# A change to a kernel

A Trainium2 kernel in raw Bass. Each change is traced through the code before it is run; then its result is given, and at the end why.

## The inputs

From the reference program:

~~~python
D_MODEL = 1024
BATCH = 1
SEQ = 512
DEPTH = 2
DEC_BATCH = 8
DEC_SEQ = 1
PAST_LEN = 256
PAGE_SIZE = 128
N_EVEN = (DEPTH + 1) // 2
N_ODD = DEPTH // 2
H_A = 4
DK_A = 64
DV_A = 2 * DK_A
Q_BLOCK = 128
H_B = 4
DK_B = 64
DV_B = 128
MLSTM_CHUNK = 128
GATE_CAP = 15.0
D_RNN = 1280
N_BLK = 5
BW = D_RNN // N_BLK
CONV_W = 4
LRU_C = 8.0
D_FF = -(-8 * D_MODEL // (3 * 256)) * 256
ALPHA = (2.0 * DEPTH) ** 0.25
BETA = (8.0 * DEPTH) ** -0.25
ALIBI_SLOPES = np.array([2.0 ** (-8.0 * (h + 1) / H_A) for h in range(H_A)], np.float32)
EVEN_SIZES = [H_A * 2 * DK_A, H_A * 2 * DK_A, H_A * DV_A, H_B * DK_B, H_B * DK_B, H_B * DV_B, H_B * DV_B, H_B, H_B]
EVEN_SPLITS = np.cumsum(EVEN_SIZES)[:-1].tolist()
P_EVEN = sum(EVEN_SIZES)
D_MIX_EVEN = H_A * DV_A + H_B * DV_B
kernel_name = "hybrid_diffattn_mlstm_rglru_decoder_step"
~~~

The reference program's inputs, by name, type and shape:

~~~text
x_prompt: float32 [1, 512, 1024]
x_sample: float32 [8, 1, 1024]
cache_k: float32 [1, 20, 128, 4, 2, 64]
cache_v: float32 [1, 20, 128, 4, 128]
state_C: float32 [1, 8, 4, 128, 64]
state_n: float32 [1, 8, 4, 64]
state_m: float32 [1, 8, 4]
state_h: float32 [1, 8, 1280]
state_conv: float32 [1, 8, 3, 1280]
page_table: int32 [8, 2]
c_prompt: float32 [1, 1024]
c_sample: float32 [8, 1024]
w_ada: float32 [2, 1024, 6144]
b_ada: float32 [2, 6144]
ln_g: float32 [2, 2, 1024]
ln_b: float32 [2, 2, 1024]
w_in_even: float32 [1, 1024, 3080]
w_out_even: float32 [1, 1024, 1024]
lam: float32 [1, 4, 64]
attn_norm_g: float32 [1, 128]
mlstm_norm_g: float32 [1, 4, 128]
b_i: float32 [1, 4]
b_f: float32 [1, 4]
w_in_odd: float32 [1, 1024, 2560]
w_out_odd: float32 [1, 1280, 1024]
conv_w: float32 [1, 4, 1280]
conv_b: float32 [1, 1280]
w_a: float32 [1, 5, 256, 256]
b_a: float32 [1, 1280]
w_x: float32 [1, 5, 256, 256]
b_x: float32 [1, 1280]
lru_lambda: float32 [1, 1280]
w_ffn_in: float32 [2, 1024, 5632]
w_ffn_out: float32 [2, 2816, 1024]
~~~

## The kernel

This version passes the check below. Parts that the changes do not touch are left out, as marked.

~~~python
from contextlib import ExitStack
import math
import numpy as np
import concourse.bass as bass
from concourse import mybir
F32 = mybir.dt.float32
F32R = mybir.dt.float32r
I32 = mybir.dt.int32
ACT = mybir.ActivationFunctionType
ALU = mybir.AluOpType
AX = mybir.AxisListType
P = 128
# ... lines 13 to 15 left out
NS = 8
HALF = 256
HS = NS // 2
HT = HALF + HS
H = 4
DK = 64
DV = 128
DR = 1280
KR = DR // P
# ... lines 25 to 28 left out
NPG = 2
NPOOL = 20
E_COLS = 3072
# ... lines 32 to 35 left out
NRAW, NSPLIT, NGRP = 4, 2, 4
SLOT = 2048
STEPS, ADA_EARLY = 18, 6
C_ID, C_MASK, C_DIST, C_SEL, C_COMB, C_SLOPE, C_DROW, C_ADA = 0, 128, 640, 1152, 2176, 2240, 2241, 2498
C_SELV = 2507
C_END = 2571
# ... lines 42 to 64 left out
def plan():
    st, use, order = {}, {}, []
    def one(*keys):
        for key in keys:
            use[key] = one.g
            one.g += 1
    one.g = 0
# ... lines 72 to 76 left out
        st[name] = s
# ... lines 78 to 97 left out
    for s in range(STEPS):
# ... lines 99 to 107 left out
        one(("mod", ADA_EARLY + s))
        if s < 15:
            one(("S", s + 1))
        if 1 <= s < 17:
            one(("T", s - 1))
        one(("sel", ADA_EARLY + s - 1))
# ... lines 114 to 121 stand in the diff
    one(("lnm", 0), ("lnq", 0))
    def ffn(l):
        for hf in range(2):
            stage(f"fi{l}{hf}", 11, 8, 256, 2)
            stage(f"fo{l}{hf}", 8, 11, 128, 1)
        one(("lnm", 2 * l + 1), ("lnq", 2 * l + 1))
# ... lines 128 to 137 left out
def trunk(nc, a, o):
    st, use, order = plan()
# ... lines 140 to 158 left out
    with ExitStack() as ctx:
        def sb(name, shape, dt=F32):
            return ctx.enter_context(nc.sbuf_tensor(name, shape, dt))
        def sem(name):
            return ctx.enter_context(nc.semaphore(name))
# ... lines 164 to 167 left out
        cn = sb("cn", [P, C_END])
# ... lines 169 to 173 left out
        OT = sb("OT", [P, KR, 40])
        sp8 = sb("sp8", [P, 4, KR])
        bT = sb("bT", [P, 101])
        gA = sb("gA", [P, 1])
        neglam = sb("neglam", [P, 1])
        ones = sb("ones", [P, P])
        onesD = sb("onesD", [P, P])
        epsc = sb("epsc", [P, 1])
        stmp = sb("stmp", [P, 2, HS])
# ... lines 183 to 189 stand in the diff
        ident = cn[:, C_ID:C_ID + P]
        base = (nc.sbuf_base + 31) // 32 * 32 if not callable(nc.sbuf_base) else None
        HTB = 2 * HT * 4
# ... lines 193 to 198 stand in the diff
        O_L = 40 * HTB
        accS, accQ = at("accS", [P, 2, HT], O_L), at("accQ", [P, 2, HT], O_L + HTB)
        sqb = [at(f"sqb{i}", [P, 2, HT], O_L + (2 + i) * HTB) for i in range(2)]
        mu, tv, rstd = (at(n, [P, 2, HT], O_L + (2 + i) * HTB) for i, n in enumerate(["mu", "tv", "rstd"]))
        db = [at(f"db{i}", [P, 2, HT], O_L + (5 + i) * HTB) for i in range(2)]
        nb = [at(f"nb{i}", [P, 2, HT], O_L + (7 + i) * HTB) for i in range(2)]
# ... lines 205 to 211 left out
        proj = at("proj", [P, 24, 2, HT], 0)
        O_M = O_U
        def am(name, shape, off, dt=F32):
            n = 4
            for x in shape[1:]:
                n *= x
            assert O_M + off + n <= O_L + 12 * HTB, name
# ... lines 219 to 237 stand in the diff
        ktok = am("ktok", [P, 4, 512], 20480)
        Sb = [at(f"Sb{i}", [P, 2, 512], 8 * HTB + i * 4096) for i in range(2)]
        Wb = [am(f"Wb{i}", [P, 512], 44960 + i * 2048) for i in range(2)]
# ... lines 241 to 265 stand in the diff
        gT = at("gT", [P, KR, 2, HT], 0)
        rT = at("rT", [P, KR, 2, HT], 10 * HTB)
        xr = at("xr", [P, KR, 3 + SEQ], 10 * HTB)
        XH, XL = at("XH", [P, KR, 2, HT], 20 * HTB, F32R), at("XL", [P, KR, 2, HT], 30 * HTB, F32R)
        aT, qT = at("aT", [P, KR, 2, HT], 20 * HTB), at("qT", [P, KR, 2, HT], 30 * HTB)
        YH, YL = at("YH", [P, KR, 2, HT], 20 * HTB, F32R), at("YL", [P, KR, 2, HT], 30 * HTB, F32R)
# ... lines 272 to 280 left out
        raw_loaded = [sem(f"raw_loaded{i}") for i in range(NRAW)]
        hi_done, lo_done = sem("hi_done"), sem("lo_done")
        filled = sem("psum_filled")
        freed = [sem(f"psum_freed{i}") for i in range(NGRP)]
        consts_loaded, x_loaded, small_loaded = sem("consts_loaded"), sem("x_loaded"), sem("small_loaded")
        memset_done = sem("memset_done")
        silu_c, c_hi, c_lo = sem("silu_c"), sem("c_hi"), sem("c_lo")
        dve_step, act_step, pool_step = sem("dve_step"), sem("act_step"), sem("pool_step")
        d_ready, n_ready, u_ready = sem("d_ready"), sem("n_ready"), sem("u_ready")
        uhi_ready, ulo_ready, x_ready = sem("uhi_ready"), sem("ulo_ready"), sem("x_ready")
        z_ready, sq_ready, acc_step = sem("z_ready"), sem("sq_ready"), sem("acc_step")
        mu_ready, var_ready, sd_ready = sem("mu_ready"), sem("var_ready"), sem("sd_ready")
        sil_ready, h_ready, hhi_ready, hlo_ready = sem("sil_ready"), sem("h_ready"), sem("hhi_ready"), sem("hlo_ready")
        evac = sem("proj_evacuated")
        act_q, dve_q = sem("act_answer"), sem("dve_ask")
        exq, pxq = sem("score_arg_ready"), sem("score_exp_ready")
        pt_ready, cm_ready = sem("pt_ready"), sem("cm_ready")
        for_pe = sem("dve_for_pe")
# ... lines 299 to 306 stand in the diff
        for_store = sem("dve_for_store")
        stored = sem("stored")
        rm_sq, rm_sd, rm_in, mix_hi, mix_lo = sem("rms_sq"), sem("rms_sd"), sem("rms_in"), sem("mix_hi"), sem("mix_lo")
        mx_ready = sem("mixed_ready")
        xr_ready, cv0, cv_ready, xch, xcl = sem("xr_ready"), sem("conv_first"), sem("conv_ready"), sem("xc_hi"), sem("xc_lo")
        i_ready, ix_ready, a_ready, q_ready, sqrt_ready = sem("i_ready"), sem("ix_ready"), sem("a_ready"), sem("q_ready"), sem("sqrt_ready")
        y_ready, yhi_ready, ylo_ready = sem("y_ready"), sem("yhi_ready"), sem("ylo_ready")
        y_stored, c_loaded, rsq_used, rr_ready = sem("y_stored"), sem("c_loaded"), sem("rsq_used"), sem("rr_ready")
        out_ready = sem("out_ready")
        zero_ready = sem("history_zero")
        block = ctx.enter_context(nc.Block())
        def ps(g):
            return psum[g % NGRP]
        def wait_filled(eng, g):
            eng.wait_ge(filled, g + 1)
        def free(ins, g):
            ins.then_inc(freed[g % NGRP], 1)
        def chain(eng, s):
            n = [0]
            def link(ins):
                n[0] += 1
                ins.then_inc(s, 1)
                eng.wait_ge(s, n[0])
            return link
        landed = {}
        def settled(eng, s, n=1):
            landed[s] = landed.get(s, 0) + n
            eng.wait_ge(s, landed[s])
        def tok(t):
            return t[:, :, 0:HALF]
        def smpl(t):
            return t[:, :, HALF:HT]
# ... lines 339 to 356 left out
                return a["w_in_odd"][0].rearrange("(k p) (c m) -> c p k m", p=P, m=256)
            if n in ("wa", "wx"):
                w = a["w_a" if n == "wa" else "w_x"][0].rearrange("n r m -> (n r) m")
                return w.rearrange("(k p) (c m) -> c p k m", p=P, m=P)
            return a["w_out_odd"][0].rearrange("(k p) (c m) -> c p k m", p=P, m=P)
# ... lines 362 to 369 stand in the diff
                if b >= 2:
                    sp.wait_ge(k_used, b - 1)
                for g in range(NPG):
                    pg = page(b, g)
# ... lines 374 to 390 stand in the diff
        @block.sync
        def _(sp):
            def load(s, c, it=None):
                gc = s.c0 + c
                slot = gc % NRAW
                if gc >= NRAW:
                    sp.wait_ge(lo_done, gc - NRAW + 1 + (0 if it is None else it * NRAW))
                v = weight_view(s)
                if s.name[:2] == "fi":
                    src = v[bass.ds(c + it * NRAW, 1)].rearrange("a p k g m -> (a p) k g m") if it is not None else v[c]
                    dst = raw[slot][:].rearrange("p (k g m) -> p k g m", k=8, g=2)
                    for g in range(2):
                        sp.dma_start(dst[:, :, g], src[:, :, g]).then_inc(raw_loaded[slot], 16)
                else:
                    src = v[bass.ds(c + it * NRAW, 1)].rearrange("a p k m -> (a p) k m") if it is not None else v[c]
                    dst = raw[slot][:, 0:s.k * s.m].rearrange("p (k m) -> p k m", m=s.m)
                    kh = s.k // 2
                    sp.dma_start(dst[:, 0:kh], src[:, 0:kh]).then_inc(raw_loaded[slot], 16)
                    sp.dma_start(dst[:, kh:], src[:, kh:]).then_inc(raw_loaded[slot], 16)
            sp.dma_start(cn[:], a["consts"]).then_inc(consts_loaded, 16)
            sp.dma_start(xtok[:], a["x_prompt"][0].rearrange("(b p) d -> p b d", p=P)).then_inc(x_loaded, 16)
            for s in order:
                if s.name == "gate":
                    gc = s.c0
                    sp.wait_ge(lo_done, gc - NRAW + 1)
                    dst = raw[gc % NRAW][:, 0:64].rearrange("p (k g m) -> p k g m", k=8, g=2)
                    src = a["w_in_even"][0][:, E_COLS:E_COLS + 8].rearrange("(k p) (g m) -> p k g m", p=P, g=2)
                    for g in range(2):
                        sp.dma_start(dst[:, :, g], src[:, :, g]).then_inc(raw_loaded[gc % NRAW], 16)
# ... lines 420 to 433 left out
            for tb in range(4):
                sp.wait_ge(out_ready, 3 + tb)
                sp.dma_start(o["y_prompt"][0][tb * P:(tb + 1) * P], ytok[tb][:]).then_inc(y_stored, 16)
            sp.wait_ge(out_ready, 7)
            sp.dma_start(o["y_sample"].rearrange("b t d -> (b t) d"), ysamp[0:NS]).then_inc(y_stored, 16)
            sp.wait_ge(y_stored, 16 * 5)
        @block.gpsimd
        def _(pool):
# ... lines 442 to 446 left out
            pool.memset(epsc[:], EPS).then_inc(memset_done, 1)
            settled(pool, memset_done)
            n = [0]
            def small(dst, src):
                pool.dma_start(dst, src).then_inc(small_loaded, 16)
# ... lines 452 to 469 left out
            def store(dst, src):
                pool.dma_start(dst, src).then_inc(stored, 16)
                stores[0] += 1
# ... lines 473 to 478 left out
            pool.wait_ge(for_store, 1)
            store(o["m_prompt"][0, 0].rearrange("(h e) -> h e", e=1), rowc[0:4, 1, SEQ - 1:SEQ])
            pool.wait_ge(stored, 16 * stores[0])
# ... lines 482 to 492 left out
            pool.wait_ge(for_store, 2)
            store(o["C_prompt"][0, 0].rearrange("h v k -> v h k"), Cst[:])
            store(o["n_prompt"][0].rearrange("a h k -> a (h k)"), nst[0:1].rearrange("p h k -> p (h k)"))
            pool.wait_ge(stored, 16 * stores[0])
            pool.wait_ge(for_store, 3)
            pool.memset(np8[:], 0.0).then_inc(region_p, 1)
            settled(pool, region_p)
            pool.dma_start(np8[0:NS, 0:256], a["state_n"][0].rearrange("b h k -> b (h k)")).then_inc(state_n_loaded, 16)
# ... lines 501 to 510 stand in the diff
                if r == 0:
                    pool.wait_ge(stored, 16 * mid_stores)
                for t in range(KD):
                    pool.wait_ge(z_ready, 8 * r + t + 1)
                    k = 16 * r + 2 * t
# ... lines 516 to 529 left out
            def ln_center(r):
                pool.wait_ge(mu_ready, r + 1)
                for t in range(KD):
                    if t >= 2:
                        pool.wait_ge(n_ready, 8 * r + t - 1)
                    pool.tensor_tensor(db[t % 2][:], xT[:, t], mu[:], ALU.subtract).then_inc(d_ready, 1)
# ... lines 536 to 549 left out
            pool.wait_ge(stored, 16 * stores[0])
        def middle_act(act, link, hi):
            act.wait_ge(evac, 24)
            nc.scalar.activation(proj[:, 20:24], proj[:, 20:24], ACT.Sigmoid).then_inc(act_q, 1)
# ... lines 554 to 558 left out
            nc.scalar.activation(rows[0:4, 0], ps(g)[0:4, :, 0:HT], ACT.Tanh, scale=1.0 / 15.0,
                                 bias=sml[0:4, 8:9]).then_inc(act_q, 1)
# ... lines 561 to 565 left out
            nc.scalar.activation(rows[0:4, 2], rows[0:4, 2], ACT.Ln, bias=1.0).then_inc(act_q, 1)
# ... lines 567 to 582 left out
            def unit_exp(u):
                n = (u % 4 + 1) * P
                act.wait_ge(pb_ready, u + 1)
                for j in range(2):
                    ins = nc.scalar.activation(Sb[u % 2][:, j, 0:n], Sb[u % 2][:, j, 0:n], ACT.Exp,
                                               bias=st8[u % 2][:, j:j + 1], accum_out=st8[u % 2][:, 2 + j:3 + j])
                    ins.then_inc(smax_ready, 1)
                    settled(act, smax_ready)
            def head_rows(h):
# ... lines 592 to 594 left out
                if h >= 2:
                    act.wait_ge(for_pe, h + 2)
# ... lines 597 to 599 left out
            def head_state_weights(h):
                nc.scalar.activation(ncT[:], cmB[h % 2][:, 0, SEQ - 1:SEQ], ACT.Copy, scale=-1.0).then_inc(cm_ready, 1)
                settled(act, cm_ready)
                if h >= 1:
                    act.wait_ge(for_pe, h + 3)
                nc.scalar.activation(wl[:], acol[:, :, h], ACT.Exp, bias=ncT[:]).then_inc(cm_ready, 1)
                settled(act, cm_ready)
            def decay(k):
# ... lines 608 to 610 left out
                nc.scalar.activation(Ex[k % 2][:, 0:n], Ex[k % 2][:, 0:n], ACT.Exp, scale=-1.0,
                                     bias=acol[:, quarter, h:h + 1]).then_inc(pxq, 1)
# ... lines 613 to 621 left out
            act.wait_ge(for_store, 1)
            for s_ in range(STEPS):
# ... lines 624 to 627 left out
                    unit_exp(s_)
                    decay(s_)
                if s_ >= 1:
                    hi(ada.c0 + ADA_EARLY + s_ + 1)
                if 1 <= s_ < 17:
                    unit_wT(s_ - 1)
# ... lines 634 to 639 stand in the diff
            nc.scalar.activation(sm8[0:NS, 24:28], sm8[0:NS, 0:4], ACT.Exp, scale=-1.0).then_inc(act_q, 1)
            settled(act, act_q)
            act.wait_ge(dve_q, 6)
# ... lines 643 to 660 stand in the diff
                    act.wait_ge(freed[g % NGRP], g // NGRP + 1)
                else:
                    act.wait_ge(mx_ready, t - 3)
                nc.scalar.activation(MH[:, t], mxb[t % 2][:], ACT.Identity).then_inc(mix_hi, 1)
                settled(act, mix_hi)
        def cm_sem(ins):
# ... lines 667 to 670 left out
        def _(act):
            link = chain(act, act_step)
            def hi(c):
# ... lines 674 to 679 left out
                if s.name == "gate":
                    src = raw[c % NRAW][:, 0:64].rearrange("p (k g m) -> p k g m", k=8, g=2)
                    dst = whi[c % 2][:, 0:1024].rearrange("p (k g m) -> p k g m", k=8, m=32)[:, :, 0:2, 0:4]
# ... lines 683 to 700 left out
            nc.scalar.activation(cH[:, :, 0:9], ps(use["tc"])[:, 0, 0:72].rearrange("p (k c) -> p k c", c=9),
                                 ACT.Identity).then_inc(c_hi, 1)
# ... lines 703 to 712 left out
            nc.scalar.activation(sp8[:, 1], sp8[:, 1], ACT.Ln, bias=1.0).then_inc(act_q, 1)
            settled(act, act_q)
            def split_u(q):
                r = q - 1
                for t in range(KD):
                    if r >= 0:
                        act.wait_ge(n_ready, 8 * r + t + 1)
                        lt = lnT if r == 3 else lnA
                        nc.scalar.activation(xT[:, t], nb[t % 2][:], ACT.Identity, scale=lt[:, t, r:r + 1],
                                             bias=lt[:, t, 4 + r:5 + r]).then_inc(x_ready, 1)
                        settled(act, x_ready)
                    if q < 4:
                        act.wait_ge(u_ready, 8 * q + t + 1)
                        nc.scalar.activation(UH[:, t], ub[t % 2][:], ACT.Identity).then_inc(uhi_ready, 1)
                        settled(act, uhi_ready)
            def squares(r, t):
# ... lines 729 to 731 left out
                nc.scalar.activation(sqb[t % 2][:], xT[:, t], ACT.Square).then_inc(sq_ready, 1)
                settled(act, sq_ready)
            def ln_sqrt(r):
                act.wait_ge(var_ready, r + 1)
                nc.scalar.activation(tv[:], tv[:], ACT.Sqrt).then_inc(sd_ready, 1)
                settled(act, sd_ready)
            def ffn(l):
                for hf in range(2):
                    s = st[f"fi{l}{hf}"]
                    for c in range(s.n):
# ... lines 742 to 751 left out
                        if l == 1 and hf == 0 and c == 0:
                            act.wait_ge(stored, 16 * count["rows_stored"])
                        nc.scalar.activation(HH[:, c], hb[c % 2][:], ACT.Identity).then_inc(hhi_ready, 1)
# ... lines 755 to 758 left out
                        if hf == 1 and c >= 1:
                            squares(2 * l + 1, c - 1)
                squares(2 * l + 1, KD - 1)
                ln_sqrt(2 * l + 1)
            split_u(0)
            for c in range(12):
# ... lines 765 to 770 stand in the diff
                    squares(0, 2 * c - 2)
                    squares(0, 2 * c - 1)
            squares(0, 6)
            squares(0, 7)
            ln_sqrt(0)
# ... lines 776 to 779 left out
            for c in range(s.n):
                hi(s.c0 + c + 2)
                for m in range(2):
# ... lines 783 to 788 left out
                    else:
                        t -= KR
                        act.wait_ge(xr_ready, t + 1)
                        nc.scalar.activation(tok(xc[:, t]), xr[:, t, 0:SEQ].rearrange("p (a b) -> p a b", a=2),
                                             ACT.Identity, scale=OT[:, t, 32:33],
                                             bias=OT[:, t, 36:37]).then_inc(cv0, 1)
                        settled(act, cv0)
            for t in range(KR):
                act.wait_ge(cv_ready, 1)
                nc.scalar.activation(XH[:, t], xc[:, t], ACT.Identity).then_inc(xch, 1)
                settled(act, xch)
            for w, col in (("wa", 37), ("wx", 38)):
                s = st[w]
                for c in range(2):
                    for b in range(5):
# ... lines 804 to 806 left out
                        if w == "wa":
                            if g == s.g0:
                                act.wait_ge(for_store, 8)
# ... lines 810 to 820 left out
            act.wait_ge(xcl, KR)
            act.wait_ge(ix_ready, KR)
            act.wait_ge(freed[(st["wx"].g0 + 9) % NGRP], (st["wx"].g0 + 9) // NGRP + 1)
            for t in range(KR):
# ... lines 825 to 828 left out
                nc.scalar.activation(isb[t % 2][:], aT[:, t], ACT.Square).then_inc(a_ready, 1)
                settled(act, a_ready)
            for t in range(KR):
                act.wait_ge(q_ready, t + 1)
                nc.scalar.activation(qT[:, t], qT[:, t], ACT.Sqrt).then_inc(sqrt_ready, 1)
                settled(act, sqrt_ready)
            for t in range(KR):
                act.wait_ge(y_ready, t + 1)
                nc.scalar.activation(YH[:, t], ysb[t % 2][:], ACT.Identity).then_inc(yhi_ready, 1)
# ... lines 838 to 848 left out
        def middle_dve(dve, link, lo, modulation_rows, select, modulation_sums):
            v = nc.vector
            v.tensor_copy(smp[:, 0:20].rearrange("p t (a b) -> p t a b", a=2), proj[:, 0:20, :, HALF:HT]).then_inc(for_pe, 1)
            settled(dve, for_pe)
            v.tensor_scalar(sml[0:4, 8:9], bgi[0:4, 0:1], 1.0 / 15.0, None, ALU.mult).then_inc(dve_q, 1)
# ... lines 854 to 879 left out
            v.tensor_copy(rows[0:4, 5, 0, 8:16].rearrange("p (a b) -> p a b", a=2), smpl(x_f)).then_inc(for_pe, 1)
# ... lines 881 to 895 left out
            v.memset(sml[:, 10:11], 0.0).then_inc(for_store, 1)
# ... lines 897 to 936 left out
            def state_keys(h):
# ... lines 938 to 940 left out
                v.tensor_tensor(kw[:], bkv[:, :, 512 + h * DK:512 + (h + 1) * DK],
                                wl[:].unsqueeze(2).broadcast_to([P, 4, DK]), ALU.mult).then_inc(pt_ready, 1)
                settled(dve, pt_ready)
            def head_end(h):
# ... lines 945 to 958 left out
                v.memset(sml[:, 10:11], 0.0).then_inc(for_pe, 1)
# ... lines 960 to 981 left out
            v.memset(sml[:, 10:11], 0.0).then_inc(for_store, 1)
            settled(dve, for_store)
            v.memset(sml[:, 10:11], 0.0).then_inc(region_q, 1)
            settled(dve, region_q)
            v.memset(sml[:, 10:11], 0.0).then_inc(for_store, 1)
# ... lines 987 to 989 left out
            for i, key in enumerate(("stokA", "stokB")):
                g = use[key]
                wait_filled(dve, g)
                free(v.tensor_copy(stok[0:NS, i * 1024:(i + 1) * 1024], ps(g)[0:NS].rearrange("p a b -> p (a b)")), g)
                dve.wait_ge(freed[g % NGRP], g // NGRP + 1)
# ... lines 995 to 1016 stand in the diff
            link(v.tensor_reduce(sm8[0:NS, 44:48], np8[0:NS, 256:512].rearrange("p (r d) -> p r d", d=DK), AX.X, ALU.add))
            sel8 = cn[0:NS, C_SEL:C_SEL + 1024].rearrange("p (b m) -> p b m", b=8)
            link(v.tensor_tensor(s8[0:NS, 0:64].rearrange("p (b r) -> p b r", b=8), sel8[:, :, 0:8],
                                 sm8[0:NS, 40:48].unsqueeze(1).broadcast_to([NS, 8, 8]), ALU.mult))
# ... lines 1021 to 1026 stand in the diff
            link(v.tensor_tensor(sm8[0:NS, 16:20], ig, sm8[0:NS, 0:4], ALU.subtract))
            v.tensor_tensor(sm8[0:NS, 20:24], sm8[0:NS, 4:8], sm8[0:NS, 0:4], ALU.subtract).then_inc(dve_q, 1)
            settled(dve, dve_q)
            q_, k_ = stok[0:NS, 1536:1792], stok[0:NS, 1792:2048]
            link(v.tensor_tensor(np8[0:NS, 256:512], q_, k_, ALU.mult))
            link(v.tensor_reduce(sm8[0:NS, 28:32], np8[0:NS, 256:512].rearrange("p (h k) -> p h k", h=H), AX.X, ALU.add))
# ... lines 1033 to 1052 left out
            v.memset(sml[:, 10:11], 0.0).then_inc(for_store, 1)
            settled(dve, for_store)
            v.memset(sml[:, 10:11], 0.0).then_inc(for_pe, 1)
# ... lines 1056 to 1064 left out
            v.tensor_scalar(t32[0:64, 0, 0:1], t32[0:64, 0, 2:3], -1.0, None, ALU.mult).then_inc(dve_q, 1)
# ... lines 1066 to 1068 left out
            v.tensor_scalar(Pq[0:64], Pq[0:64], t32[0:64, 0, 3:4], None, ALU.mult).then_inc(for_pe, 1)
# ... lines 1070 to 1072 left out
            v.tensor_copy(wTs[:], ps(g)[:, 0, 0:96].rearrange("p (a b) -> p a b", a=3)).then_inc(for_pe, 1)
            settled(dve, for_pe)
            dve.wait_ge(for_pe, 11)
            free(v.tensor_copy(sml[0:1, 11:12], ps(g)[0:1, 0, 0:1]), g)
            dve.wait_ge(freed[g % NGRP], g // NGRP + 1)
            def hb_view(x):
# ... lines 1079 to 1084 stand in the diff
                                 t32[:, 0].rearrange("p (h b) -> p h b", h=H), ALU.add))
            free(v.tensor_copy(sml[0:1, 11:12], ps(g)[0:1, 0, 0:1]), g)
            dve.wait_ge(freed[g % NGRP], g // NGRP + 1)
            link(v.tensor_copy(proj[:, 0:4, :, HALF:HT], t32[:, 1].rearrange("p (h a b) -> p h a b", h=H, a=2)))
            g = use["pk"]
            wait_filled(dve, g)
# ... lines 1091 to 1093 left out
            bv = smp[:, 16:20].rearrange("p h b -> p b h")
            tt = t32[:].rearrange("p a (b h) -> p a b h", h=H)
            link(v.tensor_tensor(tt[:, 0], bv, pks[:, :, 8:12], ALU.mult))
            link(v.tensor_tensor(tt[:, 1], CqS[:], pks[:, :, 12:16], ALU.mult))
            link(v.tensor_tensor(tt[:, 0], tt[:, 0], tt[:, 1], ALU.add))
            for hf in range(2):
# ... lines 1100 to 1118 stand in the diff
                v.tensor_tensor(ML[:, t], mxb[t % 2][:], MH[:, t].bitcast(F32), ALU.subtract).then_inc(mix_lo, 1)
                settled(dve, mix_lo)
            for t in range(8):
                g = use[("rb", t)]
                wait_filled(dve, g)
                src = proj[:, t] if t < 4 else proj[:, 12 + t]
# ... lines 1125 to 1127 left out
                if t >= 4:
                    v.tensor_tensor(mxb[t % 2][:], mxb[t % 2][:], proj[:, 16 + t], ALU.mult).then_inc(mx_ready, 1)
# ... lines 1130 to 1134 left out
        def _(dve):
            link = chain(dve, dve_step)
            v = nc.vector
            def lo(c):
# ... lines 1139 to 1142 left out
                if s.name == "gate":
                    src = raw[c % NRAW][:, 0:64].rearrange("p (k g m) -> p k g m", k=8, g=2)
# ... lines 1145 to 1161 left out
            v.memset(sml[:, 1:2], 0.0).then_inc(c_lo, 1)
# ... lines 1163 to 1171 left out
            def setup_dve():
# ... lines 1173 to 1207 left out
                v.tensor_scalar(lamr[0:1, 261:262], lamr[0:1, 260:261], -LAM_INIT, None, ALU.add).then_inc(for_pe, 1)
# ... lines 1209 to 1249 left out
            def make_u(q):
                r = q - 1
                def low(t):
                    dve.wait_ge(uhi_ready, 8 * q + t + 1)
                    v.tensor_tensor(UL[:, t], ub[t % 2][:], UH[:, t].bitcast(F32), ALU.subtract).then_inc(ulo_ready, 1)
# ... lines 1255 to 1448 left out
            v.tensor_copy(xsm[:].rearrange("p k (a b) -> p k a b", a=2), xT[:, :, :, HALF:HT]).then_inc(for_pe, 1)
            settled(dve, for_pe)
            for tb in range(4):
# ... lines 1452 to 1456 left out
                v.memset(sml[:, 7:8], 0.0).then_inc(out_ready, 1)
# ... lines 1458 to 1462 left out
        def middle_pe(pe, begin, done, mod_products, mod_select):
# ... lines 1464 to 1488 left out
            pe.wait_ge(for_pe, 3)
# ... lines 1490 to 1498 left out
            def head_rows(h):
                g = use[("bc", h)]
                begin(g)
                sel = cn[0:4, C_SEL + h * P:C_SEL + (h + 1) * P]
# ... lines 1503 to 1584 left out
            mod_select(ada, 23)
            pe.wait_ge(for_store, 3)
            for key, tiles in (("stokA", list(range(8))), ("stokB", [8, 9, 10, 11, 12, 13, 14, 15])):
                g = use[key]
                begin(g)
                for i, t in enumerate(tiles):
# ... lines 1591 to 1602 stand in the diff
            for pg in range(NPG):
                T.transpose(ps(g)[0:64, 0, pg * P:(pg + 1) * P], Sc[:, pg], ident)
            done(T.matmul(ps(g)[0:64, 1, 0:1], s8[0:NS, 0:64], ones[0:NS, 0:1], start=True, stop=True))
            g = use["wT"]
            begin(g)
            pe.wait_ge(for_pe, 10)
            for pg in range(NPG):
                T.matmul(ps(g)[:, 0, pg * 32:(pg + 1) * 32], Pq[0:64, pg * P:(pg + 1) * P], Comb[0:64], start=True, stop=True)
            done(T.matmul(ps(g)[:, 0, 64:96], Pq[0:64, 256:257].broadcast_to([64, P]), Comb[0:64], start=True, stop=True))
            g = use["pvs"]
# ... lines 1613 to 1626 stand in the diff
            pe.wait_ge(for_pe, 9)
            for b in range(NS):
# ... lines 1629 to 1651 stand in the diff
            T = nc.tensor
            def begin(g, it=None, per=0):
                if g >= NGRP:
                    pe.wait_ge(freed[g % NGRP], g // NGRP if it is None else g // NGRP + it * per)
            def done(ins):
                ins.then_inc(filled, 1)
            def products(s, c, xh, xl, it=None):
                gc = s.c0 + c
                pe.wait_ge(lo_done, gc + 1 if it is None else gc + 1 + it * NRAW)
# ... lines 1661 to 1711 left out
            def setup_pe():
# ... lines 1713 to 1726 left out
                pe.wait_ge(for_pe, 1)
                done(T.matmul(ps(use["lam"])[:, 0, 0:1], ones[0:1, :], lamr[0:1, 261:262], start=True, stop=True))
            def mod_products(s, c, it=None):
                gc = s.c0 + c
                pe.wait_ge(lo_done, gc + 1 if it is None else gc + 1 + it * NRAW)
# ... lines 1732 to 1738 left out
            def mod_select(s, c, it=None):
# ... lines 1740 to 1742 left out
                pe.wait_ge(freed[gm % NGRP], gm // NGRP + 1 if it is None else gm // NGRP + 1 + it * 2)
# ... lines 1744 to 1779 left out
            pe.wait_ge(xcl, KR)
# ... lines 1781 to 1831 left out
    arrays, ins = {}, {}
# ... lines 1833 to 1835 left out
        ins[name] = nc.dram_tensor(f"in_{name}", arr.shape, mybir.dt.from_np(arr.dtype), kind="ExternalInput").ap()
# ... lines 1837 to 1840 left out
~~~

## The check

Each version is built for the chip and then run in the instruction-level simulator with its race detector on. The run must end, and the outputs must be finite and agree with the reference within bounds. A version can fail by a data race, a semaphore race, a deadlock, NaN or inf, wrong values, a read of memory that it has not written, or a refusal by the build. The simulator fills memory that was never written with NaN and refuses most reads of bytes that still belong to an earlier tile.

## Change 1, to the kernel above

~~~diff
--- before.py
+++ after.py
@@ -114,8 +114,7 @@
     one(("sel", 23), "stokA", "stokB")
     for b in range(NS):
         one(("qb", b))
-    one("st", "wT", "pvs", "pk")
-    one("rms")
+    one("rms", "st", "wT", "pvs", "pk", "rmsS")
     for t in range(8):
         one(("rb", t))
     stage("eout", 4, 8, 256, 2)
@@ -183,7 +182,6 @@
         sml = sb("sml", [P, 64])
         psig = sb("psig", [P, 1])
         xrS = sb("xrS", [P, KR, NS])
-        tS = sb("tS", [P, 2, KR, NS])
         pgt = sb("pgt", [P, 16], I32)
         mpv = sb("mpv", [P, H])
         bgi = sb("bgi", [P, 2])
@@ -193,6 +191,9 @@
         cH = nc.alloc_sbuf_tensor_at("cH", [P, KD, 18], F32R, offset=base)
         OS = nc.alloc_sbuf_tensor_at("OS", [P, KR, 20], F32, offset=base)
         base += KR * 20 * 4
+        smp = nc.alloc_sbuf_tensor_at("smp", [P, 20, NS], F32, offset=base)
+        tS = nc.alloc_sbuf_tensor_at("tS", [P, 2, KR, NS], F32, offset=base)
+        base += 20 * NS * 4
         def at(name, shape, off, dt=F32):
             return nc.alloc_sbuf_tensor_at(name, shape, dt, offset=base + off)
         O_U = 24 * HTB
@@ -219,19 +220,18 @@
             return at(name, shape, O_M + off, dt)
         vtok = am("vtok", [P, 4, 512], 0)
         bkv = am("bkv", [P, 4, 768], 8192)
-        stok = am("stok", [P, 2048], 20480)
-        smp = am("smp", [P, 24, NS], 28672)
+        stok = am("stok", [P, 2048], 8192)
         rowc = am("rowc", [P, 2, SEQ], 29440)
         acol = am("acol", [P, 4, H], 33536)
         gst = sml[:, 16:24]
         ncT = am("ncT", [P, 1], 33632)
         wl = am("wl", [P, 4], 33664)
         kw = am("kw", [P, 4, DK], 33696)
-        Cst = am("Cst", [P, H, DK], 34720)
-        nst = am("nst", [P, H, DK], 35744)
+        Cst = am("Cst", [P, H, DK], 53024)
+        nst = am("nst", [P, H, DK], 54048)
         cmB = [am(f"cmB{i}", [P, 2, 512], 36768 + i * 4096) for i in range(2)]
         PTall = am("PT", [P, 1280], 20480)
-        Ex = [am("Ex0", [P, 512], 25600), am("Ex1", [P, 512], 53152)]
+        Ex = [am("Ex0", [P, 512], 25600), am("Ex1", [P, 512], 34720)]
         pt_off = [0, 512, 896, 1152]
         PT = [PTall[:, pt_off[i]:pt_off[i] + 512 - i * P] for i in range(4)]
         rows = am("rows", [P, 6, 2, HT], 36768)
@@ -241,25 +241,33 @@
         wTb = [am(f"wTb{i}", [P, 512], 49056 + i * 2048) for i in range(2)]
         st8 = [am(f"st8{i}", [P, 8], 55200 + i * 32) for i in range(2)]
         modrow = am("modrow", [P, 2, 256], 56192)
+        rsq = [at(f"rsq{i}", [P, 2, HT], (4 + i) * HTB) for i in range(2)]
+        selr = at("selr", [P, NS * P], 6 * HTB + 4 * 4096, F32R)
         Kp = [am(f"Kp{i}", [P, NPG, 512], i * 4096) for i in range(2)]
-        Vp = [am(f"Vp{i}", [P, NPG, 512], 8192 + i * 4096) for i in range(3)]
-        kbc = am("kbc", [P, NS, 256], 29440)
-        prod = am("prod", [P, NPG, 512], 37632)
-        Sc = am("Sc", [P, NPG, 64], 41728)
-        Pq = am("Pq", [P, 257], 42240)
-        s8 = am("s8", [P, 64], 43296)
-        CqS = am("CqS", [P, NS, H], 44320)
-        wTs = am("wTs", [P, 3, 32], 44448)
-        pks = am("pks", [P, NS, 16], 44832)
-        Comb = am("Comb", [P, 32], 45344)
-        sm8 = am("sm8", [P, 96], 45472)
-        np8 = am("np8", [P, 512], 45856)
-        t32 = am("t32", [P, 2, 32], 44064)
-        Cs = am("Cs", [P, NS, 256], 47968)
+        stoks = am("stok_split", [P, 2, 1024], 16384, F32R)
+        Vp = [at(f"Vp{i}", [P, NPG, 512], 6 * HTB + i * 4096) for i in range(4)]
+        Vp += [am(f"Vp{4 + i}", [P, NPG, 512], i * 4096) for i in range(2)]
+        Vp += [am(f"Vp{6 + i}", [P, NPG, 512], 16384 + i * 4096) for i in range(2)]
+        qbc = am("qbc", [P, NS, 256], 24576)
+        rmb = [am(f"rmb{i}", [P, 2, HT], 24576 + i * HTB) for i in range(2)]
+        kbc = am("kbc", [P, NS, 256], 33280)
+        Cs = am("Cs", [P, NS, 256], 41472)
+        O_S = 49664
+        Sc = am("Sc", [P, NPG, 64], O_S)
+        Pq = am("Pq", [P, 257], O_S + 512)
+        s8 = am("s8", [P, 64], O_S + 1568)
+        CqS = am("CqS", [P, NS, H], O_S + 1824)
+        wTs = am("wTs", [P, 3, 32], O_S + 1952)
+        pks = am("pks", [P, NS, 16], O_S + 2336)
+        Comb = am("Comb", [P, 32], O_S + 2848)
+        sm8 = am("sm8", [P, 96], O_S + 2976)
+        np8 = am("np8", [P, 512], O_S + 3360)
+        t32 = am("t32", [P, 2, 32], O_S + 5408)
+        cfac = am("cfac", [P, 2, 32], O_S + 5664)
+        rsS = am("rsS", [P, 8, 2, HS], O_S + 5920)
         MH, ML = at("MH", [P, 8, 2, HT], O_U, F32R), at("ML", [P, 8, 2, HT], O_U + 8 * HTB, F32R)
-        rmb = [at(f"rmb{i}", [P, 2, HT], O_L + (4 + i) * HTB) for i in range(2)]
-        rsq = [at(f"rsq{i}", [P, 2, HT], O_L + (6 + i) * HTB) for i in range(2)]
-        mxb = [at(f"mxb{i}", [P, 2, HT], O_L + (8 + i) * HTB) for i in range(2)]
+        rrh, rrl = at("rrh", [P, 2, HT], 6 * HTB, F32R), at("rrl", [P, 2, HT], 7 * HTB, F32R)
+        mxb = [at(f"mxb{i}", [P, 2, HT], (8 + i) * HTB) for i in range(2)]
         HH, HL = at("HH", [P, KH, 2, HT], 0, F32R), at("HL", [P, KH, 2, HT], 11 * HTB, F32R)
         silb = [at(f"silb{i}", [P, 2, HT], O_L + (5 + i) * HTB) for i in range(2)]
         hb = [at(f"hb{i}", [P, 2, HT], O_L + (7 + i) * HTB) for i in range(2)]
@@ -299,8 +307,10 @@
         pb_ready, w_ready = sem("p_ready"), sem("w_ready")
         smax_ready = sem("smax_ready")
         past_k = [sem(f"past_k{i}") for i in range(2)]
-        past_v = [sem(f"past_v{i}") for i in range(3)]
-        k_used, v_used = sem("past_k_used"), sem("past_v_used")
+        past_v = [sem(f"past_v{i}") for i in range(NS)]
+        k_used = sem("past_k_used")
+        tok_hi, tok_lo, kq_ready, cq_ready = sem("tokens_hi"), sem("tokens_lo"), sem("kq_ready"), sem("cq_ready")
+        rr_hi = sem("rr_hi")
         state_loaded, region_q = sem("state_loaded"), sem("region_free")
         state_n_loaded = sem("state_n_loaded")
         region_p = sem("prompt_states_stored")
@@ -362,8 +372,6 @@
         def past(sp):
             sp.wait_ge(small_loaded, 16 * N_SMALL)
             sp.wait_ge(region_q, 1)
-            sp.dma_start(Cs[:], a["state_C"][0].rearrange("b h v k -> v (b h) k")).then_inc(state_loaded, 16)
-            pages = [None] * 16
             def page(b, g):
                 return sp.value_load(pgt[0:1, 2 * b + g:2 * b + g + 1], min_val=0, max_val=NPOOL - 1)
             def load_k(b):
@@ -374,17 +382,20 @@
                     src = a["cache_k"][0][bass.ds(pg, 1)].rearrange("a p h j d -> (a p) (h j d)")
                     sp.dma_start(Kp[b % 2][:, g], src).then_inc(past_k[b % 2], 16)
             def load_v(b):
-                if b >= 3:
-                    sp.wait_ge(v_used, b - 2)
+                if b >= 4:
+                    sp.wait_ge(k_used, 7 if b == 4 else 8)
                 for g in range(NPG):
                     pg = page(b, g)
                     src = a["cache_v"][0][bass.ds(pg, 1)].rearrange("a p h d -> (a p) (h d)")
-                    sp.dma_start(Vp[b % 3][:, g], src).then_inc(past_v[b % 3], 16)
-            for b in range(NS):
+                    sp.dma_start(Vp[b][:, g], src).then_inc(past_v[b], 16)
+            load_k(0)
+            load_k(1)
+            sp.dma_start(Cs[:], a["state_C"][0].rearrange("b h v k -> v (b h) k")).then_inc(state_loaded, 16)
+            for b in range(2, NS):
                 load_k(b)
-                if b < 3:
-                    load_v(b)
-            for b in range(3, NS):
+                if b < 6:
+                    load_v(b - 2)
+            for b in range(4, NS):
                 load_v(b)
         N_SMALL = 15
         count = {}
@@ -501,10 +512,21 @@
             pool.wait_ge(for_store, 5)
             store(o["k_sample"][0].rearrange("b t h j d -> (b t) (h j d)"), stok[0:NS, 512:1024])
             store(o["v_sample"][0].rearrange("b t h d -> (b t) (h d)"), stok[0:NS, 1024:1536])
+            pool.wait_ge(state_loaded, 16)
+            for b in range(NS):
+                pool.wait_ge(kq_ready, 2 * b + 1)
+                pool.tensor_tensor(qbc[:, b], qbc[:, b], Cs[:, b], ALU.mult).then_inc(cq_ready, 1)
+                settled(pool, cq_ready)
             pool.wait_ge(for_store, 6)
             store(o["m_sample"][0], sm8[0:NS, 0:4])
             store(o["n_sample"][0].rearrange("b h k -> b (h k)"), np8[0:NS, 256:512])
             pool.wait_ge(for_store, 7)
+            C4 = Cs[:].rearrange("p b (h k) -> p (b h) k", h=H)
+            K4 = kbc[:].rearrange("p b (h k) -> p (b h) k", h=H)
+            pool.wait_ge(kq_ready, 2 * NS)
+            link(pool.tensor_tensor(K4, K4, cfac[:, 0].unsqueeze(2).broadcast_to([P, 32, DK]), ALU.mult))
+            link(pool.tensor_tensor(C4, C4, cfac[:, 1].unsqueeze(2).broadcast_to([P, 32, DK]), ALU.mult))
+            link(pool.tensor_tensor(C4, C4, K4, ALU.add))
             store(o["C_sample"][0].rearrange("b h v k -> v (b h) k"), Cs[:].rearrange("p b (h k) -> p (b h) k", h=H))
             mid_stores = count["middle"] = stores[0]
             def ln_sums(r):
@@ -634,6 +656,24 @@
                 if s_ < 16 and quarter == 0:
                     head_state_weights(h)
             hi(ada.c0 + ada.n + 1)
+            act.wait_ge(for_store, 5)
+            nc.scalar.activation(stoks[0:NS, 0].rearrange("p (a c) -> p a c", a=2),
+                                 stok[0:NS].rearrange("p (a c) -> p a c", c=512)[:, 0:4:3], ACT.Identity).then_inc(tok_hi, 1)
+            settled(act, tok_hi)
+            nc.scalar.activation(selr[0:NS], cn[0:NS, C_SEL:C_SEL + NS * P], ACT.Identity).then_inc(tok_hi, 1)
+            settled(act, tok_hi)
+            for b in range(NS):
+                g = use[("qb", b)]
+                wait_filled(act, g)
+                for i, dst in enumerate((qbc, kbc)):
+                    nc.scalar.activation(dst[:, b], ps(g)[:, 1, i * 256:(i + 1) * 256], ACT.Identity).then_inc(kq_ready, 1)
+                    settled(act, kq_ready)
+            for t in range(8):
+                src = proj[:, t] if t < 4 else proj[:, 12 + t]
+                if t >= 2:
+                    act.wait_ge(rsq_used, t - 1)
+                nc.scalar.activation(tok(rsq[t % 2]), tok(src), ACT.Square).then_inc(rm_sq, 1)
+                settled(act, rm_sq)
             act.wait_ge(dve_q, 5)
             nc.scalar.activation(sm8[0:NS, 16:24], sm8[0:NS, 16:24], ACT.Exp).then_inc(act_q, 1)
             settled(act, act_q)
@@ -643,18 +683,21 @@
             nc.scalar.activation(Pq[0:64], Pq[0:64], ACT.Exp, bias=t32[0:64, 0, 0:1],
                                  accum_out=t32[0:64, 0, 1:2]).then_inc(act_q, 1)
             settled(act, act_q)
-            act.wait_ge(for_pe, 12)
-            act.wait_ge(stored, 16 * count["middle"])
-            for t in range(8):
-                src = proj[:, t] if t < 4 else proj[:, 12 + t]
-                if t >= 2:
-                    act.wait_ge(rsq_used, t - 1)
-                nc.scalar.activation(rsq[t % 2][:], src, ACT.Square).then_inc(rm_sq, 1)
-                settled(act, rm_sq)
             g = use["rms"]
             wait_filled(act, g)
-            free(nc.scalar.activation(rmb[0][0:8], ps(g)[0:8, :, 0:HT], ACT.Sqrt, bias=epsc[0:8]), g)
+            free(nc.scalar.activation(tok(rmb[0][0:8]), ps(g)[0:8, :, 0:HALF], ACT.Sqrt, bias=epsc[0:8]), g)
             act.wait_ge(freed[g % NGRP], g // NGRP + 1)
+            act.wait_ge(for_pe, 12)
+            nc.scalar.activation(rsS[:, 0:4], proj[:, 0:4, :, HALF:HT], ACT.Square)
+            nc.scalar.activation(rsS[:, 4:8], proj[:, 16:20, :, HALF:HT], ACT.Square).then_inc(rm_sq, 1)
+            settled(act, rm_sq)
+            g = use["rmsS"]
+            wait_filled(act, g)
+            free(nc.scalar.activation(smpl(rmb[0][0:8]), ps(g)[0:8, :, 0:HS], ACT.Sqrt, bias=epsc[0:8]), g)
+            act.wait_ge(freed[g % NGRP], g // NGRP + 1)
+            act.wait_ge(rr_ready, 1)
+            nc.scalar.activation(rrh[0:8], rmb[1][0:8], ACT.Identity).then_inc(rr_hi, 1)
+            settled(act, rr_hi)
             for t in range(8):
                 g = use[("rb", t)]
                 if t < 4:
@@ -765,6 +808,7 @@
                 hi(st["ein"].c0 + c + 2)
             hi(st["gate"].c0 + 2)
             middle_act(act, link, hi)
+            act.wait_ge(stored, 16 * count["middle"])
             for c in range(4):
                 hi(st["eout"].c0 + c + 2)
                 if c >= 1:
@@ -995,22 +1039,23 @@
                 v.memset(sml[:, 10:11], 0.0).then_inc(for_store, 1)
                 settled(dve, for_store)
             modulation_sums(1)
-            dve.wait_ge(region_p, 1)
-            dve.wait_ge(state_loaded, 16)
-            dve.wait_ge(state_n_loaded, 16)
+            dve.wait_ge(tok_hi, 2)
+            v.tensor_tensor(stoks[0:NS, 1].rearrange("p (a c) -> p a c", a=2),
+                            stok[0:NS].rearrange("p (a c) -> p a c", c=512)[:, 0:4:3],
+                            stoks[0:NS, 0].bitcast(F32).rearrange("p (a c) -> p a c", a=2), ALU.subtract).then_inc(tok_lo, 1)
+            settled(dve, tok_lo)
             for b in range(NS):
                 g = use[("qb", b)]
                 wait_filled(dve, g)
                 dve.wait_ge(past_k[b % 2], 32 * (b // 2 + 1))
-                link(v.tensor_tensor(prod[:], Kp[b % 2][:], ps(g)[:, 0:1, :].broadcast_to([P, NPG, 512]), ALU.mult))
-                v.tensor_reduce(Sc[:, :, b * 8:(b + 1) * 8], prod[:].rearrange("p g (r d) -> p g r d", d=DK), AX.X,
+                dve.wait_ge(kq_ready, 2 * b + 2)
+                free(v.tensor_tensor(Kp[b % 2][:], Kp[b % 2][:], ps(g)[:, 0:1, :].broadcast_to([P, NPG, 512]), ALU.mult), g)
+                dve.wait_ge(freed[g % NGRP], g // NGRP + 1)
+                v.tensor_reduce(Sc[:, :, b * 8:(b + 1) * 8], Kp[b % 2][:].rearrange("p g (r d) -> p g r d", d=DK), AX.X,
                                 ALU.add).then_inc(k_used, 1)
                 settled(dve, k_used)
-                dve.wait_ge(k_used, b + 1)
-                link(v.tensor_tensor(prod[:, 0, 0:256], Cs[:, b], ps(g)[:, 1, 0:256], ALU.mult))
-                link(v.tensor_reduce(CqS[:, b], prod[:, 0, 0:256].rearrange("p (h k) -> p h k", h=H), AX.X, ALU.add))
-                free(v.tensor_copy(kbc[:, b], ps(g)[:, 1, 256:512]), g)
-                dve.wait_ge(freed[g % NGRP], g // NGRP + 1)
+            dve.wait_ge(region_p, 1)
+            dve.wait_ge(state_n_loaded, 16)
             link(v.tensor_tensor(np8[0:NS, 256:512], stok[0:NS, 0:256], stok[0:NS, 512:768], ALU.mult))
             link(v.tensor_reduce(sm8[0:NS, 40:44], np8[0:NS, 256:512].rearrange("p (r d) -> p r d", d=DK), AX.X, ALU.add))
             link(v.tensor_tensor(np8[0:NS, 256:512], stok[0:NS, 256:512], stok[0:NS, 768:1024], ALU.mult))
@@ -1021,6 +1066,8 @@
             v.scalar_tensor_tensor(Comb[0:64], cn[0:64, C_COMB + 32:C_COMB + 64], neglam[0:64, 0:1],
                                    cn[0:64, C_COMB:C_COMB + 32], ALU.mult, ALU.add).then_inc(for_pe, 1)
             settled(dve, for_pe)
+            dve.wait_ge(cq_ready, NS)
+            link(v.tensor_reduce(CqS[:], qbc[:].rearrange("p b (h k) -> p b h k", h=H), AX.X, ALU.add))
             ig, lf = gst[0:NS, 0:4], gst[0:NS, 4:8]
             link(v.tensor_tensor(sm8[0:NS, 4:8], lf, mpv[0:NS], ALU.add))
             link(v.tensor_tensor(sm8[0:NS, 0:4], sm8[0:NS, 4:8], ig, ALU.max))
@@ -1079,6 +1126,9 @@
                 return x.rearrange("p (b h) -> p h b", h=H)
             vnew = smp[:, 8:12]
             link(v.tensor_tensor(t32[:, 0].rearrange("p (h b) -> p h b", h=H), vnew, hb_view(wTs[:, 2]), ALU.mult))
+            g = use["rms"]
+            dve.wait_ge(freed[g % NGRP], g // NGRP + 1)
+            link(v.reciprocal(tok(rmb[1][0:8]), tok(rmb[0][0:8])))
             g = use["pvs"]
             wait_filled(dve, g)
             link(v.tensor_tensor(t32[:, 1].rearrange("p (h b) -> p h b", h=H), hb_view(ps(g)[:, 0, 0:32]),
@@ -1100,19 +1150,15 @@
                 link(v.tensor_copy(proj[:, 16:20, hf, HALF:HT], tt[:, 0, hf * HS:(hf + 1) * HS].rearrange("p b h -> p h b")))
             v.memset(sml[:, 10:11], 0.0).then_inc(for_pe, 1)
             settled(dve, for_pe)
-            link(v.tensor_tensor(tt[:, 0], bv, pks[:, :, 4:8], ALU.mult))
-            C4 = Cs[:].rearrange("p b (h k) -> p (b h) k", h=H)
-            K4 = kbc[:].rearrange("p b (h k) -> p (b h) k", h=H)
-            bck = lambda x: x.unsqueeze(2).broadcast_to([P, 32, DK])
-            link(v.tensor_tensor(K4, K4, bck(t32[:, 0]), ALU.mult))
-            link(v.tensor_copy(t32[:, 1].rearrange("p (b h) -> p b h", h=H), pks[:, :, 0:4]))
-            link(v.tensor_tensor(C4, C4, bck(t32[:, 1]), ALU.mult))
-            link(v.tensor_tensor(C4, C4, K4, ALU.add))
-            v.memset(sml[:, 10:11], 0.0).then_inc(for_store, 1)
+            link(v.tensor_tensor(cfac[:, 0].rearrange("p (b h) -> p b h", h=H), bv, pks[:, :, 4:8], ALU.mult))
+            v.tensor_copy(cfac[:, 1].rearrange("p (b h) -> p b h", h=H), pks[:, :, 0:4]).then_inc(for_store, 1)
             settled(dve, for_store)
-            g = use["rms"]
+            g = use["rmsS"]
             dve.wait_ge(freed[g % NGRP], g // NGRP + 1)
-            v.reciprocal(rmb[1][0:8], rmb[0][0:8]).then_inc(rr_ready, 1)
+            v.reciprocal(smpl(rmb[1][0:8]), smpl(rmb[0][0:8])).then_inc(rr_ready, 1)
+            settled(dve, rr_ready)
+            dve.wait_ge(rr_hi, 1)
+            v.tensor_tensor(rrl[0:8], rmb[1][0:8], rrh[0:8].bitcast(F32), ALU.subtract).then_inc(rr_ready, 1)
             settled(dve, rr_ready)
             def low_mixed(t):
                 dve.wait_ge(mix_hi, t + 1)
@@ -1591,12 +1637,25 @@
                     ins = T.transpose(ps(g)[0:NS, i // 4, (i % 4) * P:(i % 4 + 1) * P], smp[:, t], ident)
                 done(ins)
             pe.wait_ge(for_store, 5)
+            pe.wait_ge(tok_lo, 1)
             for b in range(NS):
                 g = use[("qb", b)]
                 begin(g)
-                sel = cn[0:NS, C_SEL + b * P:C_SEL + (b + 1) * P]
-                T.matmul(ps(g)[:, 0], sel, stok[0:NS, 0:512], start=True, stop=True)
-                done(T.matmul(ps(g)[:, 1], sel, stok[0:NS, 1536:2048], start=True, stop=True))
+                for j in range(2):
+                    for i in range(2):
+                        ins = T.matmul(ps(g)[:, j], selr[0:NS, b * P:(b + 1) * P], stoks[0:NS, i, j * 512:(j + 1) * 512],
+                                       start=(i == 0), stop=(i == 1))
+                done(ins)
+            g = use["rms"]
+            begin(g)
+            for t in range(8):
+                pe.wait_ge(rm_sq, t + 1)
+                for hf in range(2):
+                    ins = T.matmul(ps(g)[0:8, hf, 0:HALF], cn[:, C_SELV + 8 * t:C_SELV + 8 * t + 8], rsq[t % 2][:, hf, 0:HALF],
+                                   start=(t == 0), stop=(t == 7))
+                if t < 7:
+                    ins.then_inc(rsq_used, 1)
+            done(ins)
             g = use["st"]
             begin(g)
             pe.wait_ge(for_pe, 8)
@@ -1613,14 +1672,12 @@
             begin(g)
             pe.wait_ge(for_pe, 11)
             for b in range(NS):
-                pe.wait_ge(past_v[b % 3], 32 * (b // 3 + 1))
+                pe.wait_ge(past_v[b], 32)
                 for h in range(H):
                     for pg in range(NPG):
                         col = 4 * b + h
-                        ins = T.matmul(ps(g)[:, 0, col:col + 1], Vp[b % 3][:, pg, h * DV:(h + 1) * DV], wTs[:, pg, col:col + 1],
+                        ins = T.matmul(ps(g)[:, 0, col:col + 1], Vp[b][:, pg, h * DV:(h + 1) * DV], wTs[:, pg, col:col + 1],
                                        start=(pg == 0), stop=(pg == NPG - 1))
-                if b < NS - 1:
-                    ins.then_inc(v_used, 1)
             done(ins)
             g = use["pk"]
             begin(g)
@@ -1629,23 +1686,22 @@
                 ins = T.matmul(ps(g)[:, 0, 16 * b:16 * b + 16], cn[0:NS, C_SEL + b * P:C_SEL + (b + 1) * P], sm8[0:NS, 64:80],
                                start=True, stop=True)
             done(ins)
-            g = use["rms"]
+            g = use["rmsS"]
             begin(g)
+            pe.wait_ge(rm_sq, 9)
             for t in range(8):
-                pe.wait_ge(rm_sq, t + 1)
                 for hf in range(2):
-                    ins = T.matmul(ps(g)[0:8, hf, 0:HT], cn[:, C_SELV + 8 * t:C_SELV + 8 * t + 8], rsq[t % 2][:, hf],
+                    ins = T.matmul(ps(g)[0:8, hf, 0:HS], cn[:, C_SELV + 8 * t:C_SELV + 8 * t + 8], rsS[:, t, hf],
                                    start=(t == 0), stop=(t == 7))
-                if t < 7:
-                    ins.then_inc(rsq_used, 1)
             done(ins)
-            pe.wait_ge(rr_ready, 1)
+            pe.wait_ge(rr_ready, 2)
             for t in range(8):
                 g = use[("rb", t)]
                 begin(g)
                 for hf in range(2):
-                    ins = T.matmul(ps(g)[:, hf, 0:HT], cn[0:8, C_SEL + t * P:C_SEL + (t + 1) * P], rmb[1][0:8, hf],
-                                   start=True, stop=True)
+                    for r in (rrh, rrl):
+                        ins = T.matmul(ps(g)[:, hf, 0:HT], selr[0:8, t * P:(t + 1) * P], r[0:8, hf],
+                                       start=(r is rrh), stop=(r is rrl))
                 done(ins)
         @block.tensor
         def _(pe):
~~~

### Trace

1. The diff, hunk by hunk.
 - plan: "rms" moves ahead of "st", and "rmsS" is added after "pk".
 - smp and tS move to one address below `at`.
 - stok goes to 8192, Cst to 53024, nst to 54048, Ex1 to 34720.
 - The decode region is rebuilt: Vp gets eight buffers; selr, stoks, qbc and cfac are new; rmb, rsq and mxb move; rrh, rrl and rsS are added.
 - Semaphores: eight past_v; tok_hi, tok_lo, kq_ready, cq_ready and rr_hi are new; v_used goes.
 - sync: page loads are reordered. gpsimd: C·q products and the C update. scalar: token split, kq copies, earlier squares, and the `stored` wait moves to after `middle_act`.
 - vector: products in place in Kp, CqS in one reduce, cfac, reciprocals in two parts. tensor: split selections, rms in two groups, rb from rrh and rrl.

2. Addresses. HT = 260, so HTB = 2080. O_U = O_M = 49920 and O_L = 83200. The `am` limit is 28 * 2080 = 58240. O_S = 49664, and rsS ends at 49664 + 5920 + 256 = 55840, below modrow at 56192. smp is 20*8*4 = 640 bytes, and tS is 2*10*8*4 = 640, matching the step of base. The selr end is 12480 + 16384 + 4096 = 32960, below proj tile 16 at 33280. These fit.

3. Do page loads and loop counts meet? Vp0 to Vp3 lie in proj tiles 6 to 13. `load_v(0)` comes after `load_k(2)`, which waits k_used 1. Vp4 covers Kp0: b = 4 waits k_used 7, and the last user of Kp0 is b = 6, whose reduce makes the count 7. Vp5 covers Kp1 and waits 8. Vp6 and Vp7 cover stoks (16384 to 24576) after k_used 8, which follows the last qb product. Each past_v gets 2 * 16 = 32, as PE waits. Closed.

4. Can the qb loop deadlock? For b = 0, PE fills the group; ACT copies 256 columns to qbc and 256 to kbc, making kq_ready 1 then 2. DVE waits `2 * b + 2` = 2 before it multiplies Kp0 and frees the group; ACT and DVE therefore read the group one after the other. Pool waits `2 * b + 1` and then rewrites qbc[:, 0]. At b = 3 the value is 8, at b = 7 it is 16, and cq_ready ends at 8 = NS, as DVE waits before its reduce. Cs is covered by `pool.wait_ge(state_loaded, 16)`. No cycle.

5. The rms order. ACT's square t waits rsq_used t - 1 from t = 2; PE raises it for t = 0 to 6, and ACT needs at most 6. "pk" comes four groups after "rms" and so needs its bank; ACT frees it after the Pq exp, whose inputs come from "st", ahead of "pk". rmb0 lies in qbc; the Pq exp follows DVE's CqS reduce through dve_q, so qbc is dead by then. rrh is written after `act.wait_ge(rr_ready, 1)`, rrl after rr_hi 1, and PE waits rr_ready 2. Operands into the split products are F32R and were written as such by ACT or DVE. Closed.

6. np8 (53024 to 55072) lies over Cst and nst. Pool waits `stored` after the C_prompt and n_prompt stores, then waits for_store 3 and clears np8, raising region_p; DVE waits region_p. That half closes. But wTb1 is `[P, 512]` at 51104 and so ends at 53152, while Cst starts at 53024: the last 32 columns of wTb1 share 128 bytes with Cst[:, 0]. Units of quarter 3 have n = 512 and an odd index, hence wTb1, at units 3, 7, 11 and 15. The lines that write Cst and wTb are left out. If Cst[:, 0] is written per head, a later unit would spoil C_prompt; this is a likely second fault, not fully shown.

7. Now the moved wait. The old `middle_act` had `act.wait_ge(stored, 16 * count["middle"])` ahead of the squares, so every write of MH came after all middle stores. The new version puts it after `middle_act(act, link, hi)`. Inside, `nc.scalar.activation(MH[:, t], mxb[t % 2][:], ACT.Identity)` still runs. What does MH cover? It starts at O_U, so `am` offsets 0 to 16640; ML covers 16640 to 33280. kbc at 33280 and Cs at 41472 lie just past, as do sm8 and np8, so the C_sample, m_sample and n_sample stores are safe.

8. stok now lies at 8192 to 16384, wholly inside MH. Its stores are `store(o["k_sample"][0]..., stok[0:NS, 512:1024])` and the v_sample one with columns 1024 to 1536, bytes 10240 to 14336 of partitions 0 to 7. MH[:, 4] covers 8320 to 10400, MH[:, 5] 10400 to 12480, MH[:, 6] 12480 to 14560. The bytes overlap.

9. Does another wait order the completion of those DMAs before the ACT writes? Pool issues them after for_store 5, and each raises only `stored`. Between them and the end of the middle, Pool waits state_loaded, kq_ready, cq_ready, for_store 6 and 7, and its own link; none of these is raised by the stores. `pool.wait_ge(stored, 16 * mid_stores)` stands in `ln_sums`, after the mixing. cq_ready proves only that Pool had issued the stores. The path to MH is filled, freed, rr_ready and mx_ready, raised by PE, DVE and ACT. The Trainium skill's DMA page says the ordering an author has is the completion semaphore, and issuing alone proves nothing. So the DMA reads of stok and the ACT writes of MH[:, 4] to MH[:, 6] are unordered on every schedule, even if the stores usually finish long before.

10. Other neighbours: the two rsS squares share one increment on the second, and ScalarE's queue is strict FIFO. Pool's C update waits for_store 7, raised after cfac is written, and kq_ready 16 for kbc. These show no fault.

11. Weighing: the store reads against MH have no ordering line at all, and the race detector should meet that during the run. The Cst overlap would appear only as values compared at the end, and depends on lines left out. The forecast is a data race on the stok bytes between the k_sample and v_sample stores and ACT's writes of MH.

Verdict before the run: it fails with a data race (chance of passing: 6 in 100).

### Result

The version read memory that it had not written, or went out of bounds.

~~~text
RuntimeError: Attempt to read data for sbuf tensor Cst_84 (id: 72) accessed memory that's potentially conflicting with
  - wTb1_98 (line 198, 
~~~

## Trying a fix

Step 6 found it: Cst_84 at 53024 shares 128 bytes with wTb1_98; the message is cut. Both state tiles need 53152 to 55200. Steps 8 and 9 need a completion wait before MH. Likewise kbc[:, 0] covers rowc's m_prompt bytes, likely unordered without region_p.

~~~diff
--- before.py
+++ after.py
@@ -228,6 +228,6 @@
         wl = am("wl", [P, 4], 33664)
         kw = am("kw", [P, 4, DK], 33696)
-        Cst = am("Cst", [P, H, DK], 53024)
-        nst = am("nst", [P, H, DK], 54048)
+        Cst = am("Cst", [P, H, DK], 53152)
+        nst = am("nst", [P, H, DK], 54176)
         cmB = [am(f"cmB{i}", [P, 2, 512], 36768 + i * 4096) for i in range(2)]
         PTall = am("PT", [P, 1280], 20480)
@@ -513,4 +513,5 @@
             store(o["k_sample"][0].rearrange("b t h j d -> (b t) (h j d)"), stok[0:NS, 512:1024])
             store(o["v_sample"][0].rearrange("b t h d -> (b t) (h d)"), stok[0:NS, 1024:1536])
+            pool.wait_ge(stored, 16 * stores[0])
             pool.wait_ge(state_loaded, 16)
             for b in range(NS):
@@ -658,4 +659,5 @@
             hi(ada.c0 + ada.n + 1)
             act.wait_ge(for_store, 5)
+            act.wait_ge(region_p, 1)
             nc.scalar.activation(stoks[0:NS, 0].rearrange("p (a c) -> p a c", a=2),
                                  stok[0:NS].rearrange("p (a c) -> p a c", c=512)[:, 0:4:3], ACT.Identity).then_inc(tok_hi, 1)
~~~

wTb1 ends at 53152 and nst at 55200, where st8 begins, so the tiles meet without overlap. nst now shares 128 bytes with t32, written only after region_p. Pool's wait precedes cq_ready, which reaches ACT through dve_q before MH. Neither new wait forms a printed cycle. Left-out users of the moved tiles, and the first rsS square without its own increment, remain the chief risks. Chance of passing: 70 in 100.

The patched version passed the check.

The run confirms that the three hunks together pass; none was tested alone, and the patched version was not run on a chip. Moving `Cst` and `nst` cures the overlap. The `stored` wait closes the gap of steps 8 and 9, but also holds Pool's C·q products behind the two stores; a semaphore of their own, awaited by ACT before the `MH` loop, would keep that overlap. The `region_p` wait rests on left-out lines and may be needless.

## Why change 1 failed

The rule that decides the case is that the simulator refuses most reads of bytes which still belong to another tensor; it comes from the check's statement. Before the change `Cst` stood at 34720 to 35744, clear of both `wTb` buffers. Which instruction made the read is not printed.

A second rule covers the bytes of `stok`: a buffer that a DMA reads may be overwritten by an engine's compute only once the DMA is known complete, here by a wait on its semaphore. The old `act.wait_ge(stored, 16 * count["middle"])` gave that before the first write of `MH`.

On a chip, two values in one place lose whichever is written first, so if head 0's state is kept while later units fill `wTb1`, `C_prompt` would be wrong; the writing lines are not printed, and no run on a chip is shown.

The trace in hindsight. Step 6 found the cause. Step 11 then assumed that the overlap "would appear only as values compared at the end", and ranked it last on that. The check's own text says that the simulator refuses most reads of bytes that still belong to an earlier tile, and Pool awaits the stores of the prompt states before it raises `region_p`, which DVE awaits ahead of the `MH` writes, so this overlap is met before those writes.

The race of steps 8 and 9 is a real gap in the printed lines. The patched version closes it: Pool waits for both stores before it raises `cq_ready`, and ACT's writes of `MH` come after that through DVE. Whether the detector would have reported the race was not run.

Step 2 closed the space with "These fit" after checking only a few ends, those of `rsS` and `selr` among them; it did not compare `Cst` with `wTb1` there.

To carry over. When a change moves buffers to hand-set offsets, compare each new byte range, start and end, with that of every buffer that is live at the same time, and rank an overlap by when the checker first reads those bytes, not by when outputs are compared.
